# A change to a kernel

A Trainium2 kernel in raw Bass. Each change is traced through the code before it is run; then its result is given, and at the end why.

## The inputs

From the reference program:

~~~python
D_MODEL = 1024
BATCH = 1
SEQ = 512
DEPTH = 1
CHUNK = 64
N_MEM = 256
EPS = 1e-6
ROPE_THETA = 10000.0
NEG = -1e30
A_HEADS = 4
A_DK = 64
A_DV = 2 * A_DK
A_QK_W = A_HEADS * 2 * A_DK
A_WIDTH = A_HEADS * A_DV
Q_BLOCK = 128
B_HEADS = 8
B_DH = 64
B_WIDTH = B_HEADS * B_DH
B_LEFT_CHUNKS = 8
B_MAX_REL = 256
X_HEADS = 4
X_DH = D_MODEL // X_HEADS
D_FF = -(-(8 * D_MODEL) // (3 * 256)) * 256
OFF_QA = 0
OFF_KA = OFF_QA + A_QK_W
OFF_VA = OFF_KA + A_QK_W
OFF_QB = OFF_VA + A_WIDTH
OFF_KB = OFF_QB + B_WIDTH
OFF_VB = OFF_KB + B_WIDTH
OFF_GA = OFF_VB + B_WIDTH
OFF_GB = OFF_GA + D_MODEL
IN_COLS = OFF_GB + D_MODEL
GRID_W = 64
CTX_LEN = 256
D_HYENA = 512
D_GLA = D_MODEL - D_HYENA
GLA_HEADS = 4
GLA_DK = D_GLA // 2
GLA_DV = D_GLA
GLA_HEAD_DK = GLA_DK // GLA_HEADS
GLA_HEAD_DV = GLA_DV // GLA_HEADS
GATE_RANK = 16
GATE_NORMALIZER = 16.0
GLA_CHUNK = 64
SHORT_CONV = 3
FILTER_EMB = 33
FILTER_BANDS = (FILTER_EMB - 1) // 2
FILTER_HIDDEN = 64
FAST_DECAY_PCT = 0.3
def setup_inputs(seed=0):
    out = dict(first_inputs(seed))
    for name, value in second_inputs(seed + 1).items():
        if name != "x":
            out[name + "_2"] = value
    return out
def setup_inputs(seed=0):
    import zlib
    import numpy as np
    out = dict(_drawn_inputs(seed))
    spreads = {}
    factors = {'lam_k1': 3.595,
     'lam_q2': 3.807,
     'rel_bias': 8.0,
     'norm_cross_g': 8.0,
     'norm_mem_g': 6.595,
     'ctx_2': 3.68,
     'c_ctx_2': 4.791,
     'conv_b_2': 3.777,
     'gk_b_fwd_2': 8.0,
     'gk_w_bwd_2': 3.787,
     'gk_b_bwd_2': 8.0,
     'gla_norm_2': 8.0,
     'norm_ffn_g': 5.65,
     'norm_mlp_2': 3.799}
    for name, (base, spread) in spreads.items():
        noise = np.random.default_rng([zlib.crc32(name.encode()), seed]).standard_normal(out[name].shape)
        drawn = base * np.exp(spread * noise) if base else spread * noise
        out[name] = __import__('jax').numpy.asarray(drawn.astype(out[name].dtype))
    for name, factor in factors.items():
        out[name] = (out[name] * factor).astype(out[name].dtype)
    return out
~~~

## The kernel

This version passes the check below. Parts that the changes do not touch are left out, as marked.

~~~python
import collections
from contextlib import ExitStack
import concourse.bass as bass
import numpy as np
from concourse import mybir
ALU = mybir.AluOpType
ACT = mybir.ActivationFunctionType
AX = mybir.AxisListType
F32 = mybir.dt.float32
F32R = mybir.dt.float32r
P = 128
D = 1024
DT = D // P
S = 512
# ... lines 15 to 67 left out
class Own:
    def __init__(self, eng, sem):
        self.eng, self.sem, self.n = eng, sem, 0
    def mark(self, ins):
        ins.then_inc(self.sem, 1)
        self.n += 1
    def settle(self):
        self.eng.wait_ge(self.sem, self.n)
    def step(self, ins):
        self.mark(ins)
        self.settle()
def build(nc, t, out):
    ctx = ExitStack()
    with ctx:
# ... lines 82 to 97 left out
        hH = place("hH", [P, DT, S], F32R)
        hL = place("hL", [P, DT, S], F32R)
# ... lines 100 to 102 left out
        tmp = [place(f"tmp{i}", [P, S]) for i in range(4)]
        ident = place("ident", [P, P])
        ones = place("ones", [P, P])
        swap = place("swap", [P, P])
# ... lines 107 to 124 left out
        qA = z("qA", 0, [P, 4, S])
        kA = z("kA", 8, [P, 4, S])
# ... lines 127 to 132 left out
        rope = z("rope", 64, [P, 2, S])
# ... lines 134 to 231 left out
        ps = ctx.enter_context(nc.psum_tensor("ps", [P, 8, S], F32))
        def bank(i, n=S, m=P):
            return ps[0:m, i, 0:n]
# ... lines 235 to 251 left out
        stages = [
            Stage("rope", 8, DT, columns(w_in)),
# ... lines 254 to 289 left out
        for s_ in stages:
# ... lines 291 to 296 left out
            elif s_.name == "hyp":
                order += [(st[name], i) for name, i in WEAVE]
            elif s_.name == "ogp":
                order += [(s_, 0), (s_, 1), (st["grp"], 0), (s_, 2), (s_, 3)]
            elif s_.name not in ("ada", "uu", "grp"):
                order += [(s_, i) for i in range(s_.n)]
        U_ = [Unit(s_, i, u) for u, (s_, i) in enumerate(order)]
        at = {(un.stage.name, un.i): un for un in U_}
        outs, in_bank, made = 0, {}, collections.Counter()
        for un in U_:
# ... lines 307 to 320 left out
        unit_done = sem("unit_done")
        bank_free = sem("bank_free")
# ... lines 323 to 332 left out
        rot_done, roped, v_turned, v_kept, sig_done = (
            sem(n) for n in ("rot_done", "roped", "v_turned", "v_kept", "sig_done"))
# ... lines 335 to 342 left out
        y_ok, silu_done, mem_in, own_v, own_a, mod_ok = (
            sem(n) for n in ("y_ok", "silu_done", "mem_in", "own_v", "own_a", "mod_ok"))
        ctx_in, gla_in, filt_in = (sem(n) for n in ("ctx_in", "gla_in", "filt_in"))
        og_h, yc_ok, yc_h = (sem(n) for n in ("og_h", "yc_ok", "yc_h"))
        h_ok, y_high, head_n = sem("h_ok"), sem("y_high"), sem("head_n")
# ... lines 348 to 397 left out
        def _(sp):
            sp.dma_start(ident[:], t["k_square"][0]).then_inc(tok_in, 16)
            sp.dma_start(tok[:], t["x"][0].rearrange("(t p) d -> p t d", p=P)).then_inc(tok_in, 16)
            for k, dst in enumerate((swap, anti)):
# ... lines 402 to 410 left out
            sp.dma_start(rope[:], t["k_rope"].rearrange("a p s -> p a s")).then_inc(tables_in, 16)
# ... lines 412 to 425 left out
            sp.wait_ge(unit_done, first_u("up"))
            sp.dma_start(memtok[:], t["mem"][0].rearrange("(t p) d -> p t d", p=P)).then_inc(mem_in, 16)
            load(at["up", 3].u, at["cq", 3].u)
            sp.wait_ge(bank_free, first_out("cq"))
# ... lines 430 to 448 left out
            pool.wait_ge(rel_out, 16)
            pool.dma_start(hankel[:], bass.AP(bias_dram, MAX_REL - P + 1, [[1, P], [768, B_HEADS], [1, S]])).then_inc(rel_back, 16)
            for un in U_:
                s_, n = un.stage, width(un.stage)
                pool.wait_ge(high_done, un.u + 1)
                pool.tensor_tensor(WL[un.slot][:, 0:s_.kt, 0:n], raw[un.slot][:, 0:s_.kt, 0:n],
                                   WH[un.slot][:, 0:s_.kt, 0:n].bitcast(F32),
                                   ALU.subtract).then_inc(low_done, 1)
        @block.scalar
        def _(act):
            own = Own(act, own_a)
            act.wait_ge(const_in, CONSTS_IN)
            def high(u):
                if u >= len(U_):
                    return
                un = U_[u]
                act.wait_ge(slab_in[un.slot], un.turn * 16 + 16)
                if u >= SLOTS:
                    act.wait_ge(unit_done, u - SLOTS + 1)
                s_, n = un.stage, width(un.stage)
                act.activation(WH[un.slot][:, 0:s_.kt, 0:n], raw[un.slot][:, 0:s_.kt, 0:n],
                               ACT.Copy).then_inc(high_done, 1)
            def follow(name, after=None, lo=0):
                for i in range(lo, st[name].n):
                    high(at[name, i].u + SLOTS)
                    if after:
                        after(at[name, i])
            def prep_tile(n, n0, k, dst, squares):
                act.wait_ge(x_t, n0 + k + 1)
                if k >= 2:
                    act.wait_ge(x_acc, n0 + k - 1)
                act.activation(dst, bank(3 + k % 2, n), ACT.Copy).then_inc(x_c, 1)
                act.wait_ge(x_c, n0 + k + 1)
                act.activation(squares[k % 2][:, 0:n], dst, ACT.Square).then_inc(x_sq, 1)
            def prep(tiles, n0, keep):
                for k in range(DT):
                    prep_tile(tiles * P, n0, k, keep[:, k, :], tmp[2:4])
            def root_table():
                own.step(act.activation(warm[:], ones[:, 0:1], ACT.Sqrt))
            def stat(name, dst, n=S):
                root_table()
                act.wait_ge(stat_v, stat_no[name] + 1)
                act.activation(dst[:, 0:n], tmp[3][:, 0:n], ACT.Sqrt).then_inc(stat_r, 1)
            def squared(un, g=None, second=None):
                name, i = un.stage.name, un.i
                act.wait_ge(bank_free, un.out + 1)
                if i >= 2:
                    act.wait_ge(res[name], i - 1)
                act.activation(tmp[i % 2][:], x[:, i, :], ACT.Square).then_inc(res_sq[name], 1)
                if second:
                    act.activation(tmp[2 + i % 2][:], x[:, i, :], ACT.Square, scale=vcol(second, i)).then_inc(res_sq[name], 1)
                if g:
                    act.activation(hH[:, i, :], x[:, i, :], ACT.Identity, scale=vcol(g, i)).then_inc(res_high[name], 1)
            prep(ST, 0, x)
            act.wait_ge(vec_ok, 1)
            for k in range(DT):
                act.activation(hH[:, k, :], x[:, k, :], ACT.Identity, scale=vcol("norm_mix_g", k)).then_inc(mix_high, 1)
            stat("x", r)
            for u in range(SLOTS):
                high(u)
            for h in range(B_HEADS):
                act.wait_ge(rel_mm, h + 1)
                act.activation(bias_t[:, h, :], bank(5 + h % 2), ACT.Copy, scale=float(B_DH) ** 0.5).then_inc(bias_ok, 1)
            act.activation(cS[:, :, 0], vec[:, VEC_AT["c_2"]:VEC_AT["c_2"] + DT], ACT.Silu).then_inc(silu_c, 1)
# ... lines 513 to 519 stand in the diff
                    act.activation(dst[:, 0:tt, i * P:(i + 1) * P],
                                   bank(5 + (n0 + i) % 2, tt * P).rearrange("p (t c) -> p t c", c=P),
                                   ACT.Copy).then_inc(v_kept, 1)
                return one
            def values(name, dst, n0, tt=ST):
                one = keep_v(dst, n0, tt)
                for i in range(st[name].n):
                    high(at[name, i].u + SLOTS)
                    if i >= 1:
                        one(i - 1)
                one(st[name].n - 1)
            values("va", vA, 0)
            values("vb", vB, 4)
            def exp_ab(g):
                kind, n = item(g)
                nk, k = (n % ST + 1) * P, 2 * (n % 4)
                act.wait_ge(maxed["ab"], g + 1)
                if kind == "a":
                    if n >= 4:
                        act.wait_ge(turned["ab"], g - 3)
                    for c in range(2):
                        ins = act.activation(pA[n % 4][:, c, 0:nk], bank(3 + 2 * (n % 2) + c, nk), ACT.Exp,
                                             bias=tiny[:, k + c:k + c + 1], scale=A_DK ** -0.5,
                                             accum_out=tiny[:, 8 + k + c:9 + k + c])
                else:
                    ins = act.activation(pB[n % 4][:, 0:nk], pB[n % 4][:, 0:nk], ACT.Exp,
                                         bias=tiny[:, k:k + 1], scale=1.0, accum_out=tiny[:, 8 + k:9 + k])
                ins.then_inc(exped["ab"], 1)
            def keep_ab(m):
                kind, n = item(m)
                h, qt = n // ST, n % ST
                act.wait_ge(turned["ab"], m + 1)
                if kind == "a" and h >= 2:
                    act.wait_ge(pv_done["ab"], h - 1)
                if kind == "b" and h >= 1:
                    act.wait_ge(pv_done["ab"], A_HEADS + max(h - 1, 0))
                dst = (attA if kind == "a" else attB)[h % 2]
                act.activation(dst[:, 0:qt + 1, qt * P:(qt + 1) * P],
                               bank(7, (qt + 1) * P).rearrange("p (t c) -> p t c", c=P),
                               ACT.Copy).then_inc(kept["ab"], 1)
            for g in range(STEPS):
                if g < AB:
                    exp_ab(g)
                un, part = half_at(g)
                if part:
                    high(un.u + SLOTS)
                if 0 <= g - 2 < AB:
                    keep_ab(g - 2)
                if g == 37:
                    for h in range(A_HEADS):
                        act.wait_ge(head_v, h + 1)
                        act.activation(tmp[h][:], tmp[h][:], ACT.Sqrt).then_inc(head_r, 1)
                if g == AB:
                    act.wait_ge(maxed["ab"], AB)
                    for k in range(4):
                        act.wait_ge(head_n, k + 1)
                        act.activation(yaH[:, k, :], qA[:, k, :], ACT.Copy).then_inc(y_high, 1)
                if g == AB + 2:
                    for k in range(3):
                        act.wait_ge(out_b, k + 1)
                        act.activation(ybH[:, k, :], qB[:, k, :], ACT.Copy).then_inc(y_high, 1)
            act.wait_ge(out_b, 4)
            act.activation(ybH[:, 3, :], qB[:, 3, :], ACT.Copy).then_inc(y_high, 1)
            def memory_high(k):
                prep_tile(MEM, 8, k, mem_t[k % 2][:], mem_sq)
                act.activation(memH[:, k, :], mem_t[k % 2][:], ACT.Identity, scale=vcol("norm_mem_g", k)).then_inc(mem_high, 1)
            for i in range(2 * DT):
                j = i // 2 + i % 2 * DT
                act.wait_ge(bank_free, at["gate", j].out + 1)
                act.activation(gates[:, j, :], gates[:, j, :], ACT.Sigmoid).then_inc(sig_done, 1)
                high(at["up", i].u + SLOTS)
                if i % 2:
# ... lines 592 to 595 left out
                    act.activation(mgH[:, k, :], tmp[1 + 2 * (k % 2)][:], ACT.Copy).then_inc(mg_high, 1)
            memory_high(DT - 1)
            stat("mem", rm, MEM)
            follow("out", lambda un: squared(un, g="norm_cross_g"))
# ... lines 600 to 602 left out
            follow("mk", lo=SLOTS)
# ... lines 604 to 611 left out
            def keep_c(m):
# ... lines 613 to 616 left out
                act.activation(pcT[h % 2][:, :, qt * P:(qt + 1) * P],
                               bank(7, MEM).rearrange("p (t c) -> p t c", c=P), ACT.Copy).then_inc(kept["c"], 1)
            def high_c(h):
                act.wait_ge(pv_done["c"], h + 1)
                for j, b_ in enumerate((2, 6)):
                    ins = act.activation(oH[:, 2 * h + j, :], bank(b_), ACT.Copy)
# ... lines 623 to 639 left out
            follow("co", context)
            stat("ctx", rc, MEM)
            stat("ffn", r)
            def keep_rows(i):
                if i % 4 == 3:
# ... lines 645 to 647 left out
                    act.wait_ge(unit_done, at["ada", i].u + 1)
                    act.activation(rows[b % 2][:], bank(5, S, 4), ACT.Copy).then_inc(row_kept, 1)
                    act.wait_ge(row_kept, b + 1)
                    act.dma_start(mod_dram[:, b * S:(b + 1) * S], rows[b % 2][:]).then_inc(row_out[b % 2], 16)
            for i in range(2 * FT):
                un = at["gu", i]
                high(un.u + SLOTS)
                if i % 2 == 0:
                    act.wait_ge(bank_free, un.out + 1)
                    act.activation(tmp[i // 2 % 3][:], tmp[i // 2 % 3][:], ACT.Silu).then_inc(silu_done, 1)
                else:
                    act.wait_ge(prod_ok, i // 2 + 1)
                    act.activation(fH[:, i // 2, :], tmp[3][:], ACT.Copy).then_inc(f_high, 1)
# ... lines 661 to 684 left out
            def high_ab(un):
                if un.i % 2:
                    tt = un.i // 2
                    act.wait_ge(ab_done, tt + 1)
                    for j in range(2):
                        ins = act.activation(abH[:, j, tt, :], ab[j][:], ACT.Copy)
# ... lines 691 to 694 left out
            follow("dn1", high_ab)
            follow("dn2", lambda un: squared(un, second="norm_final_g"))
# ... lines 697 to 699 left out
            def modulate(n0, n, shift, dh, tiles=range(DT)):
                for k in tiles:
                    modulate_tile(n0, n, shift, dh, k)
            def keep_spec(un, dst, m=P):
                high(un.u + SLOTS)
                act.activation(dst, bank(un.bank, S, m), ACT.Copy).then_inc(bank_free, 1)
            shift_1 = lambda k: mod[:, k, 0:1]
            root_table()
            act.wait_ge(bank_free, at["dn2", 7].out + 1)
# ... lines 709 to 717 left out
            modulate(0, S, shift_1, hH, (0,))
            for i, some in enumerate(((1, 2), (3, 4), (5, 6), (7,))):
                keep_spec(at["sb", i], spec[:, HT + i, :])
                modulate(0, S, shift_1, hH, some)
            follow("qp")
# ... lines 723 to 731 left out
            def keep_gla_v(i):
                act.wait_ge(v_turned, 16 + i + 1)
                c = slice(i * P, (i + 1) * P)
                act.activation(vG[:, :, c], bank(6).rearrange("p (t c) -> p t c", c=P), ACT.Copy)
                act.activation(vGc[:, :, c], bank(7, MEM).rearrange("p (t c) -> p t c", c=P), ACT.Copy).then_inc(v_kept, 1)
# ... lines 737 to 752 left out
            def keep_kend(g):
                act.wait_ge(kend_mm, g + 1)
                act.activation(kendT[g][:], bank(7).rearrange("p (t c) -> p t c", c=P), ACT.Copy)
                act.activation(kendcT[g][:], bank(2, MEM).rearrange("p (t c) -> p t c", c=P), ACT.Copy).then_inc(kend_kept, 1)
# ... lines 757 to 769 left out
            def high_Y(k):
                act.wait_ge(y_t, k + 1)
                act.activation(YH[:, k, :], tmp[2 * (k % 2)][:], ACT.Copy)
                act.activation(YH[:, HT + k, :], tmp[2 * (k % 2) + 1][:], ACT.Copy).then_inc(y_h, 1)
# ... lines 774 to 792 left out
            for s_ in range(len(FILL) + 1):
# ... lines 794 to 807 left out
                if s_ == 8:
                    act.wait_ge(bank_free, at["ogp", 3].out + 1)
# ... lines 810 to 814 left out
                for tt in range(HT):
                    if TURN_STEP[tt] == s_:
                        act.wait_ge(wt_mm, tt + 1)
                        act.activation(wtH[:, tt, :], bank(5 + tt % 2), ACT.Copy).then_inc(wt_h, 1)
# ... lines 819 to 821 left out
            for k in range(HT):
                act.activation(yH[:, HT + k, :], og[:, k, :], ACT.Copy).then_inc(og_h, 1)
            follow("inv")
            act.wait_ge(x_moved, 16)
            act.dma_start(x[:], x_dram[:]).then_inc(x_moved, 16)
            for c in range(HT):
                act.wait_ge(yc_ok, c + 1)
                act.activation(yH[:, c, :], tmp[2 + c % 2][:], ACT.Copy).then_inc(yc_h, 1)
            root_table()
            follow("wo", squared)
            act.wait_ge(stat_v, stat_no["mlp2"] + 1)
            act.activation(tok_r[:, 0:4], tok_r[:, 0:4], ACT.Sqrt).then_inc(tok_rr, 1)
            modulate(16, S, lambda k: mod[:, 24 + k, 0:1], hH)
# ... lines 835 to 839 left out
            def hidden_high(q):
                def one(un):
                    act.wait_ge(bank_free, un.out + 1)
                    act.activation(mH[q % 2][:, un.i, :], tmp[un.i % 3][:], ACT.Square).then_inc(m_high, 1)
                return one
            for name, q in (("m1_0", 0), ("m1_1", 1), ("m2_0", 0), ("m1_2", 2), ("m2_1", 1), ("m1_3", 3),
# ... lines 846 to 848 left out
                follow(name, hidden_high(q) if name[1] == "1" else last_tile if q == 3 else None)
# ... lines 850 to 855 left out
        def _(pe):
            def prep_tile(src, tiles, n0, k):
                if k >= 2:
                    pe.wait_ge(x_c, n0 + k - 1)
                for i in range(tiles):
                    ins = pe.transpose(ps[:, 3 + k % 2, i * P:(i + 1) * P], src[:, i, k * P:(k + 1) * P], ident[:])
                ins.then_inc(x_t, 1)
            def prep(src, tiles, n0):
                for k in range(DT):
                    prep_tile(src, tiles, n0, k)
# ... lines 866 to 878 left out
            def unit(un, rh, rl, n=S, m=P, extra=None):
                pe.wait_ge(high_done, un.u + 1)
                if un.free:
                    pe.wait_ge(bank_free, un.free)
                for dst, rh_, rl_, n_ in [(bank(un.bank, n, m), rh, rl, n)] + ([extra(un)] if extra else []):
                    k, kt = 0, un.stage.kt
                    for w, a in ((WH, rh_), (WH, rl_), (WL, rh_)):
                        if w is WL:
                            pe.wait_ge(low_done, un.u + 1)
                        for q in range(kt):
                            ins = pe.matmul(dst, w[un.slot][:, q, 0:m], a[:, q, :], start=(k == 0), stop=(k == 3 * kt - 1))
                            k += 1
                ins.then_inc(unit_done, 1)
            def half(un, part, rh, rl):
                if part == 0:
                    pe.wait_ge(low_done, un.u + 1)
                    if un.free:
                        pe.wait_ge(bank_free, un.free)
                for q in range(4 * part, 4 * part + 4):
                    for e, (w, a) in enumerate(((WH, rh), (WH, rl), (WL, rh))):
                        ins = pe.matmul(bank(un.bank), w[un.slot][:, q, :], a[:, q, :], start=(q == 0 and e == 0),
                                        stop=(q == DT - 1 and e == 2))
                if part:
                    ins.then_inc(unit_done, 1)
            def begin(un):
                pe.wait_ge(low_done, un.u + 1)
                if un.free:
                    pe.wait_ge(bank_free, un.free)
            def piece(un, rh, rl, some, c0, kt):
                for c, q in enumerate(some, c0):
                    for e, (w, a) in enumerate(((WH, rh), (WH, rl), (WL, rh))):
                        ins = pe.matmul(bank(un.bank), w[un.slot][:, q, :], a[:, q, :],
                                        start=(c == 0 and e == 0), stop=(c == kt - 1 and e == 2))
                if c == kt - 1:
                    ins.then_inc(unit_done, 1)
            def opening(name, rh, rl, order, ready, group):
                first = [at[name, j] for j in range(group)]
                for un in first:
                    begin(un)
                for c, (value, q) in enumerate(order):
                    if value:
                        pe.wait_ge(ready, value)
                    for un in first:
                        piece(un, rh, rl, [q], c, un.stage.kt)
            def after_opening(name, rh, rl, order, ready, group=1):
                opening(name, rh, rl, order, ready, group)
                units(name, rh, rl, S, group)
            def tiles(n0=0, n=DT):
                return [(n0 + k + 1, k) for k in range(n)]
            def units(name, rh, rl, n=S, lo=0, hi=None):
                for i in range(lo, st[name].n if hi is None else hi):
                    unit(at[name, i], rh, rl, n)
            def turn_final(k):
                pe.wait_ge(fin_h, k + 1)
                if k >= 2:
                    pe.wait_ge(fin_c, k - 1)
                for i in range(ST):
                    ins = pe.transpose(ps[:, 3 + k % 2, i * P:(i + 1) * P], tmp[2 + k % 2][:, i * P:(i + 1) * P], ident[:])
                ins.then_inc(fin_t, 1)
            pe.wait_ge(tok_in, 32)
            prep(tok, ST, 0)
            pe.wait_ge(const_in, CONSTS_IN)
            pe.wait_ge(vec_in, 16 * len(VEC_ROWS))
            pe.transpose(ps[:, 0, 0:VEC_SPLIT], vecload[0:VEC_SPLIT, 0, :], ident[0:VEC_SPLIT, 0:VEC_SPLIT])
            n = VECS - VEC_SPLIT
            pe.transpose(ps[:, 1, 0:n], vecload[0:n, 1, :], ident[0:n, 0:n]).then_inc(vec_t, 1)
            stat("x", x_acc, DT)
            pe.wait_ge(rel_back, 16)
            for h in range(B_HEADS):
                if h >= 2:
                    pe.wait_ge(bias_ok, h - 1)
                for b in range(ST):
                    d = ST - 1 - b
# ... lines 952 to 967 stand in the diff
                    pe.wait_ge(v_kept, c - 1)
                for q in range(tt):
                    ins = pe.transpose(ps[:, 5 + c % 2, q * P:(q + 1) * P], tmp[un.i % 2][:, q * P:(q + 1) * P], ident[:])
                ins.then_inc(v_turned, 1)
            def values(name, rh, rl, c0, n=S):
                last_i = st[name].n
                for i in range(last_i + 1):
                    if i < last_i:
                        unit(at[name, i], rh, rl, n)
                    if i >= 1:
                        turn_v(at[name, i - 1], c0 + i - 1, n // P)
            values("va", hH, hL, 0)
            values("vb", hH, hL, 4)
            def score_ab(g):
                kind, n = item(g)
                h, qt = n // ST, n % ST
                nk = (qt + 1) * P
                q = slice(qt * P, (qt + 1) * P)
                if kind == "a":
                    if n >= 2:
                        pe.wait_ge(exped["ab"], g - 1)
                    for c in range(2):
                        rows = slice(64 * c, 64 * c + 64)
                        ins = pe.matmul(ps[:, 3 + 2 * (n % 2) + c, 0:nk], qA[rows, h, q], kA[rows, h, 0:nk],
                                        start=True, stop=True)
                else:
                    if n < 3:
                        pe.wait_ge(exped["ab"], A_ITEMS)
                    else:
                        pe.wait_ge(maxed["ab"], g - 2)
                    rows = slice(64 * (h % 2), 64 * (h % 2) + 64)
                    ins = pe.matmul(bank(3 + n % 3, nk), qB[rows, h // 2, q], kB[rows, h // 2, 0:nk],
                                    start=True, stop=True)
                ins.then_inc(scored["ab"], 1)
            def turn_ab(m):
                kind, n = item(m)
                pe.wait_ge(normed["ab"], m + 1)
                if m:
                    pe.wait_ge(kept["ab"], m)
                src = pA[n % 4][:, 0, :] if kind == "a" else pB[n % 4][:]
                for b in range(n % ST + 1):
                    ins = pe.transpose(ps[:, 7, b * P:(b + 1) * P], src[:, b * P:(b + 1) * P], ident[:])
                ins.then_inc(turned["ab"], 1)
            def weigh_ab(head):
                pe.wait_ge(kept["ab"], ST * (head + 1))
                if head < A_HEADS:
                    h = head
                    if h:
                        pe.wait_ge(out_a, h)
                    v, c, rows, src = vA, slice(h * P, (h + 1) * P), slice(0, P), attA[h % 2]
                else:
                    h = head - A_HEADS
                    if h == 0:
                        pe.wait_ge(out_a, A_HEADS)
                    elif h % 2 == 0:
                        pe.wait_ge(out_b, h // 2)
                    v, c, rows, src = vB, slice(h * B_DH, (h + 1) * B_DH), slice(64 * (h % 2), 64 * (h % 2) + 64), attB[h % 2]
                for b in range(ST):
                    ins = pe.matmul(ps[rows, 2, b * P:S], v[:, b, c], src[:, b, b * P:S],
                                    start=(b == 0), stop=True, skip_group_check=True)
                ins.then_inc(pv_done["ab"], 1)
            pe.wait_ge(roped, 8)
            pe.wait_ge(bias_ok, B_HEADS + 1)
            pe.wait_ge(bank_free, first_out("qkb"))
            for g in range(STEPS):
                if g == 1:
                    pe.wait_ge(v_kept, 8)
                if g == A_ITEMS:
                    pe.wait_ge(bank_free, at["qkb", 7].out + 1)
# ... lines 1037 to 1047 left out
                if un:
                    half(un, part, hH, hL)
# ... lines 1050 to 1054 left out
            for i in range(2 * DT):
                yh, yl = (ybH, ybL) if i % 2 else (yaH, yaL)
                if i == 0:
                    opening("up", yh, yl, tiles(0, 4), y_ok, 1)
# ... lines 1059 to 1062 left out
                unit(at["up", i], yh, yl)
                if i % 2:
                    prep_tile(memtok, 2, 8, i // 2)
            opening("out", mgH, mgL, tiles(), res["up"], 1)
# ... lines 1067 to 1073 left out
            def score_c(n):
# ... lines 1075 to 1077 left out
                if n % ST == 0:
                    pe.wait_ge(bank_free, at["cq", 2 * h + 1].out + 1)
# ... lines 1080 to 1099 left out
            for i in range(3):
                unit(at["cq", i], hH, hL)
# ... lines 1102 to 1104 left out
            for s_ in range(C_ITEMS + 4):
# ... lines 1106 to 1108 left out
                if un:
                    half(un, part, hH, hL)
# ... lines 1111 to 1131 left out
            for i in range(DT):
# ... lines 1133 to 1135 left out
                else:
                    unit(un, oH, oL)
# ... lines 1138 to 1140 left out
            def ada(i):
# ... lines 1142 to 1150 left out
                ins.then_inc(unit_done, 1)
# ... lines 1152 to 1167 left out
            for i in range(2 * FT):
                if i == 0:
                    opening("gu", hH, hL, tiles(), res["co"], 1)
                    stat("ffn", res["co"], DT)
                else:
                    unit(at["gu", i], hH, hL)
                ada(i)
            pe.wait_ge(res["gu"], 15)
            for i in range(8):
                unit(at["dn0", i], fH[:, 0:8], fL[:, 0:8])
# ... lines 1178 to 1182 left out
            for i in range(8):
                unit(at["dn1", i], fH[:, 8:15], fL[:, 8:15])
# ... lines 1185 to 1191 left out
            for i in range(8):
                unit(at["dn2", i], fH[:, 15:22], fL[:, 15:22])
# ... lines 1194 to 1201 left out
            unit(at["sa", 0], abH[:, 0], abL[:, 0])
# ... lines 1203 to 1211 left out
            opening("qp", hH, hL, tiles(), md_ok, 2)
            units("ogp", hH, hL, S, 0, 2)
            pe.wait_ge(md_ok, 2 * DT)
            def with_context(un):
                m = width(un.stage)
                unit(un, hH, hL, S, m, lambda un: (bank(3 + un.bank, MEM, m), cH, cL, MEM))
            def gate_mm(g):
                if g:
                    pe.wait_ge(g_y, g)
                else:
                    pe.wait_ge(bank_free, at["grp", 0].out + 1)
# ... lines 1223 to 1225 left out
            def turn_gla_v(c):
                pe.wait_ge(bank_free, at["vp", c].out + 1)
# ... lines 1228 to 1236 left out
            for i in range(2):
                unit(at["ogp", 2 + i], hH, hL)
# ... lines 1239 to 1247 left out
            def turn_kend(g):
# ... lines 1249 to 1251 left out
                else:
                    pe.wait_ge(v_kept, 20)
                    pe.wait_ge(bank_free, at["vp", 3].out + 1)
# ... lines 1255 to 1327 left out
            for s_, (un, part) in enumerate(FILL):
# ... lines 1329 to 1343 left out
                if part is None:
                    pe.wait_ge(wt_l, HT)
                    unit(un, wtH, wtL)
                else:
                    half(un, part, hH, hL)
            pe.wait_ge(gh_scaled, G_HEADS)
            after_opening("inv", YH, YL, [(k + 1 if not j else 0, HT * j + k) for k in range(HT) for j in range(2)], y_l, 2)
            pe.wait_ge(bank_free, first_out("wo"))
# ... lines 1352 to 1355 left out
            after_opening("wo", yH, yL, [(k + 1, (k + HT) % DT) for k in range(DT)], y2_ok, 2)
# ... lines 1357 to 1360 left out
            for name, q in (("m1_0", 0), ("m1_1", 1), ("m2_0", 0), ("m1_2", 2), ("m2_1", 1), ("m1_3", 3),
                            ("m2_2", 2), ("m2_3", 3)):
                if name == "m1_0":
                    after_opening(name, hH, hL, tiles(2 * DT), md_ok, 2)
                elif name[1] == "1":
                    units(name, hH, hL)
                elif q < 3:
                    after_opening(name, mH[q % 2], mL[q % 2], tiles(DT * q), res["m1"])
                else:
                    opening(name, mH[1], mL[1], tiles(DT * q), res["m1"], 1)
                    for i in range(1, DT):
                        unit(at[name, i], mH[1], mL[1])
                        turn_final(i - 1)
            turn_final(DT - 1)
            pe.wait_ge(res["m2_3"], DT)
            for tt in range(ST):
                ins = pe.matmul(ps[:, 7, tt:tt + 1], acc[:, tt * P:(tt + 1) * P], ones[:, 0:1], start=True, stop=True,
                                skip_group_check=True)
            ins.then_inc(stat_sum, 1)
        @block.vector
        def _(dve):
            own = Own(dve, own_v)
            def taken(un):
                dve.wait_ge(bank_free, un.out + 1)
            def each(name, one, lo=0, hi=None):
                for i in range(lo, st[name].n if hi is None else hi):
                    one(at[name, i])
            def stat(name, n=S, sum_bank=7):
                dve.wait_ge(stat_sum, stat_no[name] + 1)
                own.step(dve.tensor_scalar(tmp[3][:, 0:n], bank(sum_bank, n), 1.0 / D, EPS, ALU.mult, ALU.add))
                dve.reciprocal(tmp[3][:, 0:n], tmp[3][:, 0:n]).then_inc(stat_v, 1)
            def low(src, g, dh, dl):
                return dve.scalar_tensor_tensor(dl, src, g, dh.bitcast(F32), ALU.mult, ALU.subtract)
            def rest(src, dh, dl):
                return dve.tensor_tensor(dl, src, dh.bitcast(F32), ALU.subtract)
            def prep(tiles, n0):
                n = tiles * P
                own.step(dve.memset(acc[:], 0.0))
                for k in range(DT):
                    dve.wait_ge(x_sq, n0 + k + 1)
                    dve.tensor_tensor(acc[:, 0:n], acc[:, 0:n], tmp[2 + k % 2][:, 0:n], ALU.add).then_inc(x_acc, 1)
                    dve.wait_ge(x_acc, n0 + k + 1)
            def keep_final(k):
                dve.wait_ge(fin_t, k + 1)
                dve.tensor_copy(final[:, :, k * P:(k + 1) * P], bank(3 + k % 2).rearrange("p (t c) -> p t c", c=P)).then_inc(fin_c, 1)
            dve.wait_ge(rel_in, 16)
            dve.tensor_copy(rel_ext[:, REL:768], rel_ext[:, REL - 1:REL].to_broadcast([B_HEADS, 768 - REL])).then_inc(rel_ok, 1)
            prep(ST, 0)
            dve.wait_ge(vec_t, 1)
            own.step(dve.tensor_copy(vec[:, 0:VEC_SPLIT], ps[:, 0, 0:VEC_SPLIT]))
            own.step(dve.tensor_copy(vec[:, VEC_SPLIT:VECS], ps[:, 1, 0:VECS - VEC_SPLIT]))
            dve.tensor_scalar(vcol("subln_g"), vcol("subln_g"), 1.0 - LAM_INIT, None, ALU.mult).then_inc(vec_ok, 1)
            dve.wait_ge(vec_ok, 1)
            stat("x")
            for k in range(DT):
                dve.wait_ge(mix_high, k + 1)
                low(x[:, k, :], vcol("norm_mix_g", k), hH[:, k, :], hL[:, k, :]).then_inc(h_ok, 1)
            dve.wait_ge(h_ok, DT)
            dve.wait_ge(tables_in, 80)
            for c in range(2):
                own.step(dve.tensor_tensor(lam_parts[:, 2 * c, :], lam_parts[:, 2 * c, :], lam_parts[:, 2 * c + 1, :], ALU.mult))
                dve.reduce_sum(lam_s[:, c:c + 1], lam_parts[:, 2 * c, :], AX.X).then_inc(lam_ok, 1)
            dve.wait_ge(lam_exp, 1)
            own.step(dve.tensor_tensor(lam_s[:, 6:7], lam_s[:, 3:4], lam_s[:, 2:3], ALU.subtract))
            own.step(dve.tensor_scalar(lam_s[:, 7:8], lam_s[:, 6:7], -LAM_INIT, None, ALU.add))
# ... lines 1426 to 1444 stand in the diff
                    dve.tensor_tensor(dst(un.i), bank(un.bank, n), rr[:, 0:n], ALU.mult).then_inc(bank_free, 1)
                return one
            def values(name, c0, rr=r, n=S):
                for i in range(st[name].n):
                    un = at[name, i]
                    dve.wait_ge(unit_done, un.u + 1)
                    if i >= 2:
                        dve.wait_ge(v_turned, c0 + i - 1)
                    dve.tensor_tensor(tmp[i % 2][:, 0:n], bank(un.bank, n), rr[:, 0:n], ALU.mult).then_inc(bank_free, 1)
                dve.wait_ge(v_turned, c0 + st[name].n)
            dve.wait_ge(silu_c, 2)
            own.step(dve.tensor_scalar(cR[:, :, 0:2], cS[:], 1.0, None, ALU.mult))
            dve.tensor_tensor(cR[:, :, 2:4], cS[:], cR[:, :, 0:2].bitcast(F32), ALU.subtract).then_inc(cond_ok, 1)
            values("va", 0)
            values("vb", 4)
            qk_tile = times_r(lambda i: (qB if i < 4 else kB)[:, i % 4, :])
            gate_tile = times_r(lambda i: gates[:, i, :])
            def evict_ab(g):
                un, part = half_at(g)
                if part:
                    if un.stage.name == "qkb":
                        qk_tile(un)
                        return
                    if un.i == 0:
                        dve.wait_ge(pv_done["ab"], 3)
                    if un.i == 4:
                        dve.wait_ge(pv_done["ab"], 4)
                    gate_tile(un)
            def max_ab(g):
                kind, n = item(g)
                h, qt = n // ST, n % ST
                nk, k = (qt + 1) * P, 2 * (n % 4)
                dve.wait_ge(scored["ab"], g + 1)
                if kind == "a":
                    both = ps[:, 3 + 2 * (n % 2):5 + 2 * (n % 2), 0:nk]
                    own.step(dve.memset(both[0:CHUNK, :, nk - CHUNK:nk], NEG))
                    own.step(dve.tensor_reduce(tiny[:, k:k + 2], both, AX.X, ALU.max))
                    dve.tensor_scalar(tiny[:, k:k + 2], tiny[:, k:k + 2], -(A_DK ** -0.5), None, ALU.mult).then_inc(maxed["ab"], 1)
                else:
                    if n >= 4:
                        dve.wait_ge(turned["ab"], g - 3)
                    own.step(dve.tensor_tensor_reduce(
                        out=pB[n % 4][:, 0:nk], in0=bank(3 + n % 3, nk), in1=bias_t[:, h, S - nk:S],
                        scale=float(B_DH) ** -0.5, scalar=-3.0e38, op0=ALU.add, op1=ALU.max,
                        accum_out=tiny[:, k:k + 1]))
                    dve.tensor_scalar(tiny[:, k:k + 1], tiny[:, k:k + 1], -1.0, None, ALU.mult).then_inc(maxed["ab"], 1)
            def norm_ab(g):
                kind, n = item(g)
                nk, k = (n % ST + 1) * P, 2 * (n % 4)
                dve.wait_ge(exped["ab"], g + 1)
                if kind == "a":
                    p1, p2 = pA[n % 4][:, 0, 0:nk], pA[n % 4][:, 1, 0:nk]
                    own.step(dve.reciprocal(tiny[:, 8 + k:10 + k], tiny[:, 8 + k:10 + k]))
                    own.step(dve.tensor_scalar(p2, p2, tiny[:, 9 + k:10 + k], lam_s[:, 7:8], ALU.mult, ALU.mult))
                    dve.scalar_tensor_tensor(p1, p1, tiny[:, 8 + k:9 + k], p2, ALU.mult, ALU.add).then_inc(normed["ab"], 1)
                else:
                    own.step(dve.reciprocal(tiny[:, 8 + k:9 + k], tiny[:, 8 + k:9 + k]))
                    p = pB[n % 4][:, 0:nk]
                    dve.tensor_scalar(p, p, tiny[:, 8 + k:9 + k], None, ALU.mult).then_inc(normed["ab"], 1)
            def keep_out(head):
                if head < A_HEADS:
                    dve.wait_ge(pv_done["ab"], head + 1)
                    dve.tensor_copy(qA[:, head, :], bank(2)).then_inc(out_a, 1)
                    dve.wait_ge(out_a, head + 1)
                    dve.tensor_tensor(tmp[head][:], qA[:, head, :], qA[:, head, :], ALU.mult).then_inc(head_sq, 1)
                elif head % 2:
                    dve.wait_ge(pv_done["ab"], head + 1)
                    dve.tensor_copy(qB[:, (head - A_HEADS) // 2, :], bank(2)).then_inc(out_b, 1)
            def y_low(k):
                src, yh, yl = (qA, yaH, yaL) if k < 4 else (qB, ybH, ybL)
# ... lines 1515 to 1517 left out
            for g in range(STEPS):
# ... lines 1519 to 1533 left out
                if 39 <= g < 43:
                    h = g - 39
                    dve.wait_ge(head_r, h + 1)
                    dve.scalar_tensor_tensor(qA[:, h, :], qA[:, h, :], vcol("subln_g"), tmp[h][:], ALU.mult, ALU.mult).then_inc(head_n, 1)
# ... lines 1538 to 1545 left out
            def memory_tile(k):
# ... lines 1547 to 1549 left out
                own.mark(low(m, vcol("norm_mem_g", k), memH[:, k, :], memL[:, k, :]))
# ... lines 1551 to 1553 left out
            for k in range(DT):
                for j in range(2):
                    un = at["up", 2 * k + j]
                    dve.wait_ge(unit_done, un.u + 1)
                    dve.wait_ge(sig_done, 2 * k + j + 1)
                    dve.tensor_tensor(tmp[2 * j][:], bank(un.bank), gates[:, j * DT + k, :], ALU.mult).then_inc(bank_free, 1)
                    taken(un)
# ... lines 1561 to 1569 left out
            def residual(name, scale=None, g=None, squares=True, done=None, second=None, after=None):
                if squares:
                    own.step(dve.memset(acc[:], 0.0))
                def one(un):
                    xm = x[:, un.i, :]
                    dve.wait_ge(unit_done, un.u + 1)
                    if scale is None:
                        dve.tensor_tensor(xm, bank(un.bank), xm, ALU.add).then_inc(bank_free, 1)
                    else:
                        dve.scalar_tensor_tensor(xm, bank(un.bank), scale(un.i), xm, ALU.mult, ALU.add).then_inc(bank_free, 1)
                    taken(un)
# ... lines 1581 to 1585 left out
                    if second:
                        own.mark(dve.tensor_tensor(acc2[:], acc2[:], tmp[2 + un.i % 2][:], ALU.add))
                    ins = dve.tensor_tensor(acc[:], acc[:], tmp[un.i % 2][:], ALU.add)
                    if g:
                        own.mark(ins)
                        dve.wait_ge(res_high[done], un.i + 1)
                        ins = low(xm, vcol(g, un.i), hH[:, un.i, :], hL[:, un.i, :])
# ... lines 1593 to 1646 left out
            for p in range(FT):
                gate_un, up_un = at["gu", 2 * p], at["gu", 2 * p + 1]
                dve.wait_ge(unit_done, gate_un.u + 1)
                dve.tensor_tensor(tmp[p % 3][:], bank(gate_un.bank), r[:], ALU.mult).then_inc(bank_free, 1)
                dve.wait_ge(unit_done, up_un.u + 1)
                dve.tensor_tensor(tmp[3][:], bank(up_un.bank), r[:], ALU.mult).then_inc(bank_free, 1)
                taken(up_un)
# ... lines 1654 to 1671 left out
            def filter_rows(un_i):
                tt = un_i // 2
                if un_i % 2 == 0:
                    dve.wait_ge(filt_in, 16 * 10)
                    dve.wait_ge(f_out, tt + 1)
                    for j in range(2):
                        own.mark(dve.tensor_tensor(hb[j][:], bank((3, 6)[tt % 2] + j), decay[:, tt, :], ALU.mult))
                    own.settle()
# ... lines 1680 to 1706 left out
            for c, (name, m, col) in enumerate((("norm_mix_2", 8, 0), ("norm_mix_2", 8, 1), ("norm_mlp_2", 32, 0))):
                own.mark(dve.scalar_tensor_tensor(gain[:, c, :], mod[:, m:m + DT, col], 1.0,
                                                  vec[:, VEC_AT[name]:VEC_AT[name] + DT], ALU.add, ALU.mult))
            own.settle()
# ... lines 1711 to 1740 left out
            modulate(0, x, bank(6), S, 3, lambda k: mod[:, k, 0:1], hH, hL)
            def copy_unit(name, i, dst, scale=1.0, also=None, m=P):
                un = at[name, i]
                dve.wait_ge(unit_done, un.u + 1)
# ... lines 1745 to 1747 left out
                ins.then_inc(bank_free, 1)
            dve.wait_ge(bank_free, at["sb", 3].out + 1)
            dve.memset(spec[0:1, HT, :], 0.0)
            dve.wait_ge(rr_mm, 2)
            for k in range(DT):
                ins = dve.scalar_tensor_tensor(x[:, k, :], x[:, k, :], vcol("norm_final_g", k), bank(5), ALU.mult, ALU.mult)
                if k < DT - 1:
                    own.mark(ins)
# ... lines 1756 to 1770 left out
            def sums(g):
# ... lines 1772 to 1774 left out
                if g < 2:
                    own.mark(dve.tensor_tensor_scan(a[:, 0:S], reset[:], b[:, 0:S], 0.0, ALU.mult, ALU.add))
                else:
                    own.mark(dve.tensor_tensor_scan(a[:, 0:S][:, ::-1], reset[:], b[:, 0:S][:, ::-1], 0.0, ALU.mult, ALU.add))
# ... lines 1779 to 1826 left out
            def conv(un):
# ... lines 1828 to 1833 left out
                dve.scalar_tensor_tensor(d3[:, :, 0:CHUNK - 1], b3[:, :, 1:CHUNK], w[2], d3[:, :, 0:CHUNK - 1],
                                         ALU.mult, ALU.add).then_inc(bank_free, 1)
                if tile >= 8:
                    taken(un)
# ... lines 1838 to 1882 left out
            def product(k):
# ... lines 1884 to 1886 left out
                dve.wait_ge(unit_done, re_un.u + 1)
# ... lines 1888 to 1891 left out
                own.mark(dve.tensor_tensor(re[:], ur, kr, ALU.mult))
                dve.tensor_tensor(im[:], ur, ks, ALU.mult).then_inc(bank_free, 1)
                taken(re_un)
                dve.wait_ge(unit_done, im_un.u + 1)
                if k == 0:
                    own.mark(dve.tensor_tensor(nyq[:], us[0:1, :], nyq[:], ALU.mult))
                own.mark(dve.tensor_tensor(yb[0][:], us, ks, ALU.mult))
                dve.tensor_tensor(yb[1][:], us, kr, ALU.mult).then_inc(bank_free, 1)
                own.settle()
                taken(im_un)
                own.mark(dve.tensor_tensor(re[:], re[:], yb[0][:], ALU.subtract))
# ... lines 1903 to 1928 left out
            def take(un, dst, m=P):
                dve.wait_ge(unit_done, un.u + 1)
                dve.tensor_copy(dst, bank(un.bank, S, m)).then_inc(bank_free, 1)
# ... lines 1932 to 1959 left out
            modulate(16, x, bank(6), S, 2, lambda k: mod[:, 24 + k, 0:1], hH, hL)
            def hidden(q):
                for i in range(DT):
                    un = at[f"m1_{q}", i]
                    dve.wait_ge(unit_done, un.u + 1)
                    dve.tensor_scalar(tmp[i % 3][:], bank(un.bank), 0.0, None, ALU.max).then_inc(bank_free, 1)
                    taken(un)
# ... lines 1967 to 2047 left out
~~~

## The check

Each version is built for the chip and then run in the instruction-level simulator with its race detector on. The run must end, and the outputs must be finite and agree with the reference within bounds. A version can fail by a data race, a semaphore race, a deadlock, NaN or inf, wrong values, a read of memory that it has not written, or a refusal by the build. The simulator fills memory that was never written with NaN and refuses most reads of bytes that still belong to an earlier tile.

## Change 1, to the kernel above

~~~diff
--- before.py
+++ after.py
@@ -513,7 +513,15 @@
             act.activation(cS[:, :, 1], vec[:, VEC_AT["c_ctx_2"]:VEC_AT["c_ctx_2"] + DT], ACT.Silu).then_inc(silu_c, 1)
             act.wait_ge(lam_ok, 2)
             act.activation(lam_s[:, 2:4], lam_s[:, 0:2], ACT.Exp).then_inc(lam_exp, 1)
-            follow("rope")
+            def swapped(un):
+                act.wait_ge(unit_done, un.u + 1)
+                if un.i >= 2:
+                    act.wait_ge(roped, un.i - 1)
+                for b in range(4):
+                    ins = act.activation(tmp[un.i % 2][32 * (b ^ 1):32 * (b ^ 1) + 32, :],
+                                         ps[32 * b:32 * b + 32, un.bank, :], ACT.Copy)
+                ins.then_inc(rot_done, 1)
+            follow("rope", swapped)
             def keep_v(dst, n0, tt=ST):
                 def one(i):
                     act.wait_ge(v_turned, n0 + i + 1)
@@ -952,16 +960,7 @@
                     ins = pe.matmul(ps[:, 5 + h % 2, b * P:(b + 1) * P], hankel[:, h, d * P:(d + 1) * P],
                                     anti[:], start=(b == 0), stop=True, skip_group_check=True)
                 ins.then_inc(rel_mm, 1)
-            for i in range(9):
-                if i == 0:
-                    opening("rope", hH, hL, tiles(), h_ok, 2)
-                elif 1 < i < 8:
-                    unit(at["rope", i], hH, hL)
-                if i >= 1:
-                    pe.wait_ge(bank_free, i)
-                    if i >= 3:
-                        pe.wait_ge(roped, i - 2)
-                    pe.matmul(bank(3 + (i - 1) % 2), swap[:], tmp[(i - 1) % 2][:], start=True, stop=True).then_inc(rot_done, 1)
+            after_opening("rope", hH, hL, tiles(), h_ok, 2)
             def turn_v(un, c, tt=ST):
                 pe.wait_ge(bank_free, un.out + 1)
                 if c >= 2:
@@ -1426,19 +1425,19 @@
             dve.wait_ge(bias_ok, B_HEADS)
             dve.memset(bias_t[0:CHUNK, :, S - CHUNK:S], NEG * float(B_DH) ** 0.5).then_inc(bias_ok, 1)
             dve.wait_ge(stat_r, 1)
-            for i in range(9):
-                if i < 8:
-                    un = at["rope", i]
-                    dve.wait_ge(unit_done, un.u + 1)
-                    dve.tensor_tensor(tmp[i % 2][:], bank(un.bank), r[:], ALU.mult).then_inc(bank_free, 1)
-                    taken(un)
-                if i >= 1:
-                    k = i - 1
-                    dve.wait_ge(rot_done, k + 1)
-                    own.mark(dve.tensor_tensor(tmp[2][:], bank(3 + k % 2), rope[:, 1, :], ALU.mult))
-                    own.step(dve.tensor_tensor(tmp[3][:], tmp[k % 2][:], rope[:, 0, :], ALU.mult))
-                    dve.tensor_tensor((qA if k < 4 else kA)[:, k % 4, :], tmp[2][:], tmp[3][:], ALU.add).then_inc(roped, 1)
-                    dve.wait_ge(roped, k + 1)
+            for k in range(2):
+                own.mark(dve.tensor_tensor(rope[:, k, :], rope[:, k, :], r[:], ALU.mult))
+            own.settle()
+            for k in range(8):
+                un = at["rope", k]
+                dve.wait_ge(unit_done, un.u + 1)
+                own.mark(dve.tensor_tensor(tmp[2][:], bank(un.bank), rope[:, 0, :], ALU.mult))
+                dve.wait_ge(rot_done, k + 1)
+                dve.tensor_tensor(tmp[3][:], tmp[k % 2][:], rope[:, 1, :], ALU.mult).then_inc(bank_free, 1)
+                taken(un)
+                own.settle()
+                dve.tensor_tensor((qA if k < 4 else kA)[:, k % 4, :], tmp[2][:], tmp[3][:], ALU.add).then_inc(roped, 1)
+                dve.wait_ge(roped, k + 1)
             def times_r(dst, rr=r, n=S):
                 def one(un):
                     dve.wait_ge(unit_done, un.u + 1)
~~~

### Trace

1. The diff, hunk by hunk.
- ScalarE: `follow("rope")` gains the callback `swapped`. It waits on `unit_done` and `roped`, reads four 32-partition blocks of `ps[:, un.bank, :]`, writes them into `tmp[un.i % 2]` at block `b ^ 1`, and increments `rot_done` on the last copy.
- TensorE: the `swap` matmul into banks 3/4 goes, with its waits on `bank_free` and `roped` and its `rot_done` increment. `after_opening("rope", ..., 2)` issues units 0 to 7.
- VectorE: `rope[:, 0:2, :]` is scaled by `r` in place. For each k, `tmp[2]` comes from `bank(un.bank)` and `tmp[3]` from `tmp[k % 2]`. `bank_free` moves to the `tmp[3]` instruction, and `roped` stays on the add.

2. The units on TensorE. `opening` with group 2 issues units 0 and 1 and `units(name, rh, rl, S, group)` issues 2 to 7, the same set as before. Each ends in `ins.then_inc(unit_done, 1)`. "rope" is the first stage, so `un.u = i` and `unit_done` reaches i + 1 after unit i. The count is 8, unchanged.

3. Semaphore counts. `rot_done` gets one increment per `swapped` call, 8 in all, and VectorE waits for k + 1, from 1 to 8. `bank_free` gets one increment per k, 8 in all, and `roped` gets 8, which matches `pe.wait_ge(roped, 8)`. Each wait can be met by the stated increment only, provided the increments arrive in order on their own engine.

4. Who reads `bank(un.bank)` after unit k? There are two readers now.
- ScalarE: `act.wait_ge(unit_done, un.u + 1)`, then `act.activation(tmp[...], ps[32 * b:32 * b + 32, un.bank, :], ACT.Copy)` for b = 0..3.
- VectorE: `dve.wait_ge(unit_done, un.u + 1)`, then `dve.tensor_tensor(tmp[2][:], bank(un.bank), rope[:, 0, :], ALU.mult)`, which covers `ps[0:128, un.bank, 0:512]`.

Both are released by the same value of the same semaphore.

5. Does anything order those two reads? Take k = 0.
- ScalarE waits for `unit_done >= 1`. The `roped` wait is skipped because `un.i < 2`. It then reads quadrants 0, 1, 2, 3 of unit 0's bank.
- VectorE waits for `unit_done >= 1` and reads all four quadrants of that bank.
- `dve.wait_ge(rot_done, k + 1)` stands after the PSUM read, not before it. It orders only the `tmp[3]` instruction and what VectorE issues after it behind the copies.
- ScalarE has no wait on anything VectorE increments after its PSUM read of the same unit. `own_v` is waited on by VectorE alone.

Take k = 4. ScalarE waits for `unit_done >= 5` and `roped >= 3`, which is VectorE's add for k = 2. VectorE's read at k = 4 follows `dve.wait_ge(roped, 4)` of trip 3 and `unit_done >= 5`. No edge joins the two reads of unit 4's bank. At k = 7 ScalarE waits for `unit_done >= 8` and `roped >= 6`, VectorE for `unit_done >= 8`, and again no edge exists.

The Trainium skill, "PSUM — Partial Sum Buffer", states that two different engines on one bank and quadrant at once raise a collision error, a ScalarE read against a VectorE read included, and that colliding readers mostly get wrong data. VectorE's read spans every quadrant, so each of the four copies shares a bank and quadrant with it. This is a PSUM bank conflict that no semaphore closes, on all eight trips. In the old loop only VectorE read `bank(un.bank)` for this stage.

6. Reuse of the bank by TensorE. `bank_free` is incremented by the `tmp[3]` instruction, which follows `dve.wait_ge(rot_done, k + 1)`, so ScalarE's copies are covered through the increment on the fourth copy. VectorE's own PSUM read is the earlier instruction on the same queue. It is marked on `own_v`, but `own.settle()` comes only after the `bank_free` increment. The same PSUM page calls the VectorE queue a strict FIFO, which speaks of order in the queue. The value of `un.free` is computed in lines left out. This is a weaker suspicion, and it would be met later than step 5, at the first unit that reuses a bank.

7. `tmp[k % 2]`: writer ScalarE, reader VectorE.
- Read after write: `dve.wait_ge(rot_done, k + 1)` stands before the read. The increment rides on the fourth copy only, and the four copies write disjoint blocks 32-63, 0-31, 96-127 and 64-95, so all 128 partitions are written.
- Write after read: for i = 2 ScalarE waits for `roped >= 1`, the add of k = 0, which follows `own.settle()` and `taken(un)` and so the read of `tmp[0]`. For i = 7, `roped >= 6` covers k = 5, the last reader of `tmp[1]`. The line `act.wait_ge(roped, un.i - 1)` closes it.
- After the loop, `values("va", 0)` writes `tmp[0]` and `tmp[1]` on VectorE after `dve.wait_ge(roped, 8)`, which lies behind `rot_done >= 8`.

8. `tmp[2]` and `tmp[3]` on VectorE. The add reads both after `taken(un)`, which waits for `bank_free >= un.out + 1`, and `own.settle()`. The next trip writes `tmp[2]` only after `dve.wait_ge(roped, k + 1)`. ScalarE's Sqrt reads `tmp[3]` in `stat`, and `dve.wait_ge(stat_r, 1)` precedes the loop. These are ordered.

9. The scaling of `rope`. It is loaded under `tables_in`, and `dve.wait_ge(tables_in, 80)` stands earlier on VectorE. `r` is ready after `stat_r >= 1`. `own.settle()` separates the in-place writes from the first read. `r` is read as `r[:]` against `[P, S]` operands elsewhere, so the shapes agree. Scaling both tables by `r` equals scaling the projection when `r` is the same on all partitions of a column, as a sum out of bank 7 suggests. The contents of `swap` and of `k_rope`, which decide whether the block swap and its signs match, are in lines left out.

10. Deadlock? ScalarE in `follow` issues `high(u + SLOTS)`, which waits for `unit_done >= u + 1`, and then `swapped`. Unit i needs `high(i)`, issued on trip i − SLOTS, before `swapped` of that trip. Unit i also needs `bank_free` of an earlier unit j, which needs `rot_done >= j + 1`, and `swapped(j)` needs only `unit_done >= j + 1` and `roped >= j - 1`. Every wait points to a lower index, so the chain runs to the end.

11. Legality of the copies. Each reads 32 partitions of PSUM in fp32 and writes 32 partitions of SBUF, both starting at 0, 32, 64 or 96. The new VectorE product has one PSUM input and one SBUF input. The Trainium skill does not say whether a ScalarE activation may start input and output in different quadrants, so a refusal at the build cannot be excluded from the printed lines.

12. Weighing. The unordered ScalarE and VectorE reads of one PSUM bank are present in the program on every schedule, first at unit 0, where both engines wait for `unit_done >= 1`. The completion-order doubt of step 6 is later and also of the race kind. A build refusal would come earlier but rests on no stated rule. A pass would need the detector to ignore read against read in PSUM. The forecast is a data race, a PSUM bank conflict on the rope unit's bank.

Verdict before the run: it fails with a data race (chance of passing: 24 in 100).

### Result

The version failed with a data race.

~~~text
PsumBankConflict: PSUM bank conflict (core 0): Activation READ(ps) and the earlier DVE READ(ps) both use PSUM bank 0, partitions 0-31, and nothing orders them: the earlier instruction is DVE instruction #33 and engine Activation is only synchronized with DVE instructions through #27.
Prior Instruction I-12852 : DVE TensorTensor wait:S[unit_done]>=1 out=[dt.float32@tmp2_65_set:[[512, 128], [1, 512]]] in=[dt.float32@ps_set:[[4096, 128], [1, 512]], dt.float32@rope_91_set:[[1024, 128], [1, 512]]] op=AluOpType.mult  update:S[own_v]++1
Current Instruction I-1702 : ACT Activation wait:S[unit_done]>=1 out=[dt.float32@tmp0_63_set+16384:[[512, 32], [1, 512]]] in=[dt.float32@ps_set:[[4096, 32], [1, 512]], 0, 1, 0] func=ActivationFunctionType.Copy 
~~~

## Trying a fix

Step 5 found this fault. The Activation READ is `swapped`'s copy of partitions 0-31. DVE #33 is the `tmp[2]` product, all 128 partitions. Both wait only for `unit_done` >= 1 on bank 0, and ScalarE knows VectorE through #27. The product must stand behind `rot_done`, and `bank_free` belongs on it.

~~~diff
--- before.py
+++ after.py
@@ -1432,7 +1432,7 @@
                 un = at["rope", k]
                 dve.wait_ge(unit_done, un.u + 1)
-                own.mark(dve.tensor_tensor(tmp[2][:], bank(un.bank), rope[:, 0, :], ALU.mult))
                 dve.wait_ge(rot_done, k + 1)
-                dve.tensor_tensor(tmp[3][:], tmp[k % 2][:], rope[:, 1, :], ALU.mult).then_inc(bank_free, 1)
+                own.mark(dve.tensor_tensor(tmp[3][:], tmp[k % 2][:], rope[:, 1, :], ALU.mult))
+                dve.tensor_tensor(tmp[2][:], bank(un.bank), rope[:, 0, :], ALU.mult).then_inc(bank_free, 1)
                 taken(un)
                 own.settle()
~~~

All four copies of a unit now precede VectorE's PSUM read through `rot_done`, and the next writer of the bank follows that read through `bank_free`, which also settles step 6. Counts stay at eight. No cycle arises, because `swapped` waits only for `unit_done` and an earlier `roped`. What remains open is whether the left-out `swap` and `k_rope` contents match an unsigned exchange of 32-row blocks. A mismatch would show as wrong values, which seems unlikely. Chance of passing: 84 in 100.

The patched version passed the check.

The run confirms that the reordered block passes; no chip ran it. It cures the fault by a real order, and gives up the overlap of VectorE's PSUM read with the four copies. "The product must stand behind `rot_done`" is too strong: copies that wait for the product would be ordered too.

## Why change 1 failed

The rule is in the Trainium skill, "PSUM — Partial Sum Buffer": two engines may not use one bank and quadrant at once, reads included. Before the change ScalarE did not read this bank in the rope stage; the swap went through TensorE from `tmp`.

A chip would be harmed when the reads overlap (not run): that page measured status 1004 and mostly wrong data for colliding readers.

The trace in hindsight. The forecast of the trace was right, and step 5 decided it.

The doubt of step 11 is settled for the build: the copies from one quadrant to another were accepted, and the patched version keeps them. Its agreement with the reference also settles step 9's doubt on the swap and the tables, which rested on left-out lines. Step 6's suspicion rested partly on the left-out `un.free`. The patched version puts `bank_free` on the PSUM read itself, and whether the old placement would be reported alone is not run.

To carry over. When a change gives a PSUM bank a second engine, check that a semaphore wait stands between the two engines' accesses to each bank and quadrant, even if both only read. A shared wait on the producer's semaphore releases both readers together and orders neither against the other.
